# A change to a kernel

A Trainium2 kernel in raw Bass. Each change is traced through the code before it is run; then its result is given, and at the end why.

## The inputs

From the reference program:

~~~python
D_MODEL = 2048
BATCH = 1
SEQ = 512
DEPTH = 1
N_MIXERS = 3
HEAD_DIM = 64
N_HEADS = D_MODEL // HEAD_DIM
BRANCH = N_HEADS * HEAD_DIM
N_KV_A = N_HEADS // 8
KV_A = N_KV_A * HEAD_DIM
WINDOW = 128
BLOCK = 128
NORM_EPS = 1e-6
NEG = -1e30
A_COLS = BRANCH + 2 * KV_A + BRANCH
B_COLS = 4 * BRANCH
C_COLS = 4 * BRANCH + N_HEADS
DEPTH_2 = 2
MEM_TOKENS = 256
EPS = 1e-6
ROPE_THETA = 10000.0
Q_BLOCK = 128
MLA_HEADS = D_MODEL // 256
QK_NOPE_DIM = 128
QK_ROPE_DIM = 64
QK_HEAD_DIM = QK_NOPE_DIM + QK_ROPE_DIM
V_HEAD_DIM = 128
Q_LORA_RANK = D_MODEL // 4
KV_LORA_RANK = D_MODEL // 8
MLA_WIDTH = MLA_HEADS * V_HEAD_DIM
CONV_WIDTH = D_MODEL // 4
CONV_K = 3
MEM_HEADS = 4
MEM_HEAD_DIM = D_MODEL // 16
MEM_WIDTH = MEM_HEADS * MEM_HEAD_DIM
MIX_WIDTH = MLA_WIDTH + CONV_WIDTH + MEM_WIDTH
IN_SPLITS = (Q_LORA_RANK, KV_LORA_RANK, QK_ROPE_DIM, CONV_WIDTH, CONV_WIDTH, CONV_WIDTH, MEM_WIDTH, MIX_WIDTH)
_drawn_inputs = setup_inputs
def setup_inputs(seed=0):
    out = dict(first_inputs(seed))
    for name, value in second_inputs(seed + 1).items():
        if name != "x":
            out[name + "_2"] = value
    return out
def setup_inputs(seed=0):
    import zlib
    import numpy as np
    out = dict(_drawn_inputs(seed))
    spreads = {}
    factors = {'q_norm_g_2': 8.0, 'kv_norm_g_2': 8.0, 'mem_norm_g_2': 8.0, 'post_norm_g_2': 3.068}
    for name, (base, spread) in spreads.items():
        noise = np.random.default_rng([zlib.crc32(name.encode()), seed]).standard_normal(out[name].shape)
        drawn = base * np.exp(spread * noise) if base else spread * noise
        out[name] = __import__('jax').numpy.asarray(drawn.astype(out[name].dtype))
    for name, factor in factors.items():
        out[name] = (out[name] * factor).astype(out[name].dtype)
    return out
~~~

## The kernel

This version passes the check below. Parts that the changes do not touch are left out, as marked.

~~~python
def build(nc, xT, memT, mem, pos, gains, gain_row, sinks, consts, window, w1, w2, out):
    from contextlib import ExitStack
    import numpy as np
    import concourse.bass as bass
    from concourse import mybir
    F32, F32R, I32 = mybir.dt.float32, mybir.dt.float32r, mybir.dt.int32
    ACT = mybir.ActivationFunctionType
    ALU = mybir.AluOpType
    AX = mybir.AxisListType
    P = 128
    D, S, MEM = 2048, 512, 256
    KT, TB, MB = D // P, S // P, MEM // P
# ... lines 13 to 19 left out
    WO, MEMORY, QL, KVL, KPE, CONV, QM, HEAD = 0, 16, 25, 29, 31, 32, 44, 48
# ... lines 21 to 35 left out
    TWO_PI, PI = float(2 * np.pi), float(np.float32(np.pi))
    TURN_A = 6.28125
    TURN_B = float(np.round((TWO_PI - TURN_A) * 2 ** 20) / 2 ** 20)
    TURN_C = TWO_PI - TURN_A - TURN_B
# ... lines 40 to 45 left out
    def chunk2(l, p, i=0, stride=0):
        slot = p % 2
        memory = p // N2 + (p % N2 >= QL)
        n = l * N2 + (N1 + p) + i * stride
        uses = l * (N2 // 2) + (N1 // 2 + p // 2) + i * (stride // 2)
        accs = l * (N2 // 2 - MEMS[slot]) + (N1 // 2 + p // 2 - memory * MEMS[slot]) + i * (stride // 2)
        return Chunk(n, slot, uses, accs, 2)
# ... lines 53 to 87 left out
    with ctx:
# ... lines 89 to 183 left out
        def pair_of(l, q):
            return chunk2(l, WO + 2 * q), chunk2(l, WO + 2 * q + 1), l * NP + (q - Q0)
# ... lines 186 to 243 left out
        def _(sp):
# ... lines 245 to 300 left out
            for l in range(LAYERS):
# ... lines 302 to 315 left out
                for p in range(4, KT):
                    load2(WO + p)
# ... lines 318 to 362 left out
        def _(pool):
# ... lines 364 to 454 left out
            for l in range(LAYERS):
# ... lines 456 to 459 left out
                pool.wait_ge(lo_done, chunk2(l, WO + 1).n + 1)
# ... lines 461 to 499 left out
        def _(pe):
# ... lines 501 to 733 left out
            def out_product(l):
                for t in (2, 3):
                    features(chunk2(l, WO + t), h_hi, h_lo)
                for q in range(Q0, Q1 + 1):
                    out_pair(l, q)
                for t in (KT - 2, KT - 1):
                    features(chunk2(l, WO + t), h_hi, h_lo)
            features_behind_y(0, WO, 0, lambda: values_first(B), 11)
            for l in range(LAYERS):
# ... lines 743 to 883 left out
                if l + 1 < LAYERS:
                    features_behind_y(l, N2 + WO, l * KT + KT, lambda: values_head(l * MLA + MLA, MLA // 2 - 1, 1), 14)
# ... lines 886 to 935 left out
        def _(act):
            def split(c, width=CW):
                act.wait_ge(loaded[c.slot], (c.uses + 1) * 16)
                if c.back is not None:
                    act.wait_ge(chunk_done, c.n + (1 - c.back))
                act.activation(hi[c.slot][:, 0:width], raw[c.slot][:, 0:width], ACT.Copy).then_inc(hi_done, 1)
# ... lines 942 to 1049 left out
            split(chunk2(0, WO + 1))
# ... lines 1051 to 1053 left out
                y_hi_tile(t)
            def t_hi(l, m):
                act.wait_ge(t_sum, (l * 2 + m // 2) * 4 + 4)
                act.activation(t_part(t_parts, m)[:, :, 0, :], t_part(t_raw, m)[:, :, 1, :], ACT.Copy).then_inc(t_high, 1)
            for t in (A, B):
                act.wait_ge(y1, t + 2)
                y_hi_tile(t)
            def reload_residual(l, w):
                slot = w % XR
                act.dma_start(xr[:, tile(slot, 2 * S)], residual[:, col(l), tile(w, 2 * S)]).then_inc(residual_in[slot], 16)
            def output_tile(l, t, slot, c, nxt, width=CW):
                if nxt is not None:
                    split(nxt, width)
                multiplied(c)
                square(acc[c.slot][:, :], t + sq_no(l, POSTN), slot)
                act.activation(g[:, tile(t)], acc[c.slot][:, :], ACT.Copy).then_inc(evacuated[c.slot], 1)
            def m_hi_piece(l, n):
                act.wait_ge(m_normed, l * KT + (n * 2 + 2))
                act.activation(m_hi[:, tile(M_FIRST[n])], m_raw[:, tile(M_FIRST[n])], ACT.Copy).then_inc(m_hi_done, 1)
            def unit_high(c, unit, src, signal):
                act.activation(hi[c.slot][:, unit], src, ACT.Copy).then_inc(signal, 1)
            def first_units(l, q):
                c, d, no = pair_of(l, q)
                w = raw[c.slot]
                act.wait_ge(loaded[c.slot], (c.uses + 1) * 16)
                if q > Q0:
                    act.wait_ge(product_done, (no - 1) * 6 + 6)
                else:
                    act.wait_ge(chunk_done, c.n - 1)
                unit_high(c, UNIT[0], w[:, A11], unit_hi)
                act.wait_ge(chunk_done, c.n - 1)
                act.wait_ge(s_sum, no * 4 + 2)
                unit_high(c, UNIT[1], s_two[:, 0:SU], unit_hi)
                unit_high(c, UNIT[2], s_two[:, SU:2 * SU], unit_hi)
                act.wait_ge(s_sum, no * 4 + 3)
                unit_high(c, UNIT[3], w[:, A21], unit_hi)
            def first_half(l, q):
                c, d, no = pair_of(l, q)
                act.wait_ge(loaded[d.slot], (d.uses + 1) * 16)
                if q > Q0:
                    act.wait_ge(half_done, no)
                else:
                    act.wait_ge(chunk_done, d.n - 1)
                act.activation(hi[d.slot][:, HALF[0]], raw[d.slot][:, HALF[0]], ACT.Copy).then_inc(half_hi, 1)
            def made_square(l, t):
                c = chunk2(l, WO + t)
                act.wait_ge(evacuated[c.slot], c.accs + 1)
                square(g[:, tile(t)], t + sq_no(l, POSTN), t % 2)
            def out_pair(l, q):
                c, d, no = pair_of(l, q)
                w = raw[c.slot]
                act.wait_ge(s_sum, no * 4 + 4)
                act.wait_ge(product_done, no * 6 + 1)
                unit_high(c, UNIT[0], w[:, A11], unit_hi)
                if q > Q0:
                    for t in (2 * q - 2, 2 * q - 1):
                        made_square(l, t)
                act.wait_ge(product_done, no * 6 + 3)
                unit_high(c, UNIT[2], w[:, A12], unit_hi)
                unit_high(c, UNIT[1], w[:, A22], hi_done)
                act.wait_ge(chunk_done, d.n - 1)
                act.activation(hi[d.slot][:, HALF[1]], raw[d.slot][:, HALF[1]], ACT.Copy).then_inc(hi_done, 1)
            def output(l):
                split(chunk2(l, WO + 2))
                output_tile(l, 0, 0, chunk2(l, WO), None)
                output_tile(l, 1, 1, chunk2(l, WO + 1), chunk2(l, WO + 3))
                for m in range(2):
                    t_hi(l, m)
                multiplied(chunk2(l, WO + 2))
                first_units(l, Q0)
                output_tile(l, 2, 0, chunk2(l, WO + 2), None)
                for m in range(2, 4):
                    t_hi(l, m)
                first_half(l, Q0)
                output_tile(l, 3, 1, chunk2(l, WO + 3), None)
                for q in range(Q0, Q1 + 1):
                    out_pair(l, q)
                    if q < Q1:
                        first_units(l, q + 1)
                        first_half(l, q + 1)
                split(chunk2(l, WO + KT - 2))
                for t in (KT - 4, KT - 3):
                    made_square(l, t)
                if l == 0:
                    act.wait_ge(angle_done, 1)
                    act.activation(cs[:, :], cs[:, :], ACT.Sin).then_inc(sin_done, 1)
                split(chunk2(l, WO + KT - 1))
                for n in range(4):
                    m_hi_piece(l, n)
                output_tile(l, KT - 2, 0, chunk2(l, WO + KT - 2), chunk2(l, MEMORY), MW[0])
                for n in range(4, ODD):
                    m_hi_piece(l, n)
                output_tile(l, KT - 1, 1, chunk2(l, WO + KT - 1), None)
            for l in range(LAYERS):
                output(l)
                split_halves(chunk2(l, MEMORY + 1))
                for w in range(XR):
                    reload_residual(l, w)
                split(chunk2(l, MEMORY + 2), MW[2])
                for t in range(KT):
                    if t in SPLIT_AT[:6]:
                        n = 3 + SPLIT_AT.index(t)
                        if n in KEYS:
                            split_halves(chunk2(l, MEMORY + n))
                        else:
                            split(chunk2(l, MEMORY + n), MW[n])
                    if t in SPLIT_AT[6:]:
                        split(chunk2(l, QL + SPLIT_AT[6:].index(t)))
                    act.wait_ge(x_new, l * KT + (t + 1))
                    act.activation(h_hi[:, tile(t)], g[:, tile(t)], ACT.Copy, scale=gn[:, col(l * GN + (GL + PRE + t))])\
                        .then_inc(h_hi_done, 1)
                    if t % 2 == 1:
                        w = t // 2
                        if w in STORE_FIRST:
                            act.dma_start(residual[:, col(l + 1), tile(w, 2 * S)], g[:, tile(w, 2 * S)]).then_inc(stored_first, 16)
                        if w + XR < ODD:
                            reload_residual(l, w + XR)
                    if t == FIRST_SQUARES[1] + 2:
                        for n in range(2):
                            square(g[:, tile(FIRST_SQUARES[n])], sq_no(l, PREN) + n, n)
                for w in STORE_LAST:
                    act.dma_start(residual[:, col(l + 1), tile(w, 2 * S)], g[:, tile(w, 2 * S)]).then_inc(stored, 16)
                def latent(p, t):
                    c = chunk2(l, p)
                    multiplied(c)
                    act.activation(g[:, tile(t)], acc[c.slot][:, :], ACT.Copy).then_inc(evacuated[c.slot], 1)
                def latent_square(t, which, j):
                    c = chunk2(l, QL + j) if which == QN else chunk2(l, KVL + j)
                    act.wait_ge(evacuated[c.slot], c.accs + 1)
                    square(g[:, tile(t)], sq_no(l, which) + j, j % 2)
                def memory_keys(half_, src):
                    act.activation(mk[:, tile(half_)], src, ACT.Copy).then_inc(mk_in, 1)
                split(chunk2(l, QL + 2))
                act.wait_ge(stored_first, (l + 1) * 16 * len(STORE_FIRST))
                latent(QL + 1, MLA + KVRT + 1)
                split(chunk2(l, QL + 3))
                for n in range(2, KT):
                    square(g[:, tile(SQUARES[n])], sq_no(l, PREN) + n, n % 2)
                memory_keys(0, ov[1][:, :])
                memory_keys(1, bank(1))
                act.activation(mv[:, :], sc[:, 1024:2048], ACT.Copy)
                latent(QL + 2, MLA + KVRT + 2)
                split(chunk2(l, KVL))
                for j in range(3):
                    latent_square(MLA + KVRT + j, QN, j)
                latent(QL + 3, MLA + KVRT + 3)
                split(chunk2(l, KVL + 1))
                latent_square(MLA + KVRT + 3, QN, 3)
                act.wait_ge(stored, (l + 1) * 16 * len(STORE_LAST))
                act.wait_ge(r_done, norm_no(l, PREN) + 1)
                act.activation(r_h, bank(1), ACT.Copy).then_inc(r_x_in, 1)
                latent(KVL, MLA)
                latent_square(MLA, KVN, 0)
                split(chunk2(l, KPE))
                latent(KVL + 1, MLA + 1)
                latent_square(MLA + 1, KVN, 1)
                def latent_hi(t, slot, count):
                    act.wait_ge(lat_normed, count)
                    act.activation(m_hi[:, tile(t)], htmp[:, tile(slot)], ACT.Copy).then_inc(lat_hi_done, 1)
                split(chunk2(l, CONV))
                for j in range(QRT):
                    latent_hi(KVRT + j, j % 2, l * 6 + (j + 1))
                act.wait_ge(kr_link, l * 4 + 4)
                for n in range(2):
                    ins = act.activation(kr_hi[64 * n:64 * n + 64, :], rot[0:64, :], ACT.Copy)
                ins.then_inc(kr_hi_done, 1)
                with act.Fori(0, CT // 2) as i:
                    for j in range(6):
                        split(chunk2(l, CONV + j + 1, i, 6))
                split(chunk2(l, QM + 1))
# ... lines 1224 to 1251 left out
                def head(i, j, first=False, last=False):
# ... lines 1253 to 1287 left out
                    if last:
                        split(chunk2(l, N2 + WO))
# ... lines 1290 to 1306 left out
                split(chunk2(l, N2 + WO + 1))
# ... lines 1308 to 1333 left out
        def _(dve):
            def split(c, width=CW):
                dve.wait_ge(hi_done, c.n + 1)
                dve.tensor_tensor(lo[c.slot][:, 0:width], raw[c.slot][:, 0:width], hi[c.slot][:, 0:width].bitcast(F32),
                                  ALU.subtract).then_inc(lo_done, 1)
# ... lines 1339 to 1513 left out
                split(chunk1(PAIR1 + 2, i))
                softmax_front(i)
                if not first:
                    y_first(i - 1)
                softmax_back(i)
                gate_first(i, zc)
            def y_lo_tile(t, count):
                dve.wait_ge(y_hi_done, count)
                dve.tensor_tensor(h_lo[:, tile(t)], g[:, tile(t)], h_hi[:, tile(t)].bitcast(F32),
                                  ALU.subtract).then_inc(y_done, 1)
            dve.wait_ge(window_in, 32)
            pair(0, True)
            dve.wait_ge(x_stored, 16)
            with dve.Fori(1, A) as i:
                pair(i, False)
            split(q_b)
            q(A, q_a)
            split(z_a)
            softmax_front(A)
            y_first(A - 1)
            softmax_back(A, lambda: q_scaled(q_b))
            q_low(B)
            split(z_b)
            softmax_front(B)
            softmax_back(B)
            split(wo_first)
            def y_while_a():
                for t in range(3):
                    y_lo_tile(t, t + 1)
            def y_while_b():
                for t in range(4, 10):
                    y_lo_tile(t, t + 1)
                dve.wait_ge(values1, A + 2)
                y_half(A, 0)
                y_lo_tile(10, 11)
                y_half(A, 1).then_inc(y1, 1)
                y_lo_tile(11, 12)
                dve.wait_ge(y1, A + 2)
            gate_first(A, z_a, y_while_a)
            dve.wait_ge(sg_done, A + 1)
            y_lo_tile(3, 4)
            gate_first(B, z_b, y_while_b)
            for t in (12, 13):
                y_lo_tile(t, t + 1)
            def t_lo(l, m):
                dve.wait_ge(t_high, l * 4 + (m + 1))
                dve.tensor_tensor(t_part(t_parts, m)[:, :, 1, :], t_part(t_raw, m)[:, :, 1, :], t_part(t_parts, m)[:, :, 0, :].bitcast(F32),
                                  ALU.subtract).then_inc(t_low, 1)
            y_first(B)
            for t in (A, B):
                y_lo_tile(t, t + 1)
            split(chunk2(0, WO + 1))
            def y_lo_tiles(before, nxt, last, split_at=KT, weights_at=KT, weights=None):
                for t in range(AHEAD - 1, KT):
                    if t == split_at:
                        split(nxt)
                    if t == weights_at:
                        weights()
                    if t == KT - 1:
                        last()
                    y_lo_tile(t, before + (t + 1))
                if split_at == KT:
                    split(nxt)
            def m_normed_piece(l, n):
                w = M_FIRST[n]
                if n % 2 == 0:
                    dve.wait_ge(m_in[n // 2], l * 16 + 16)
                for j in range(2):
                    x = tile(w * 2 + j, MEM)
                    normed(m_raw[:, x], m_raw[:, x], gn[:, col(l * KT + (w * 2 + j) + MEMG)], r_mem[:, :]).then_inc(m_normed, 1)
            def m_lo_piece(l, n):
                part = tile(M_FIRST[n])
                dve.wait_ge(m_hi_done, l * ODD + (n + 1))
                dve.tensor_tensor(m_lo[:, part], m_raw[:, part], m_hi[:, part].bitcast(F32), ALU.subtract).then_inc(m_done, 1)
            rope = Links(rope_link, 0)
            ang, kf, tmp = cs[:, :], zt[:, :], dg[:, :]
            def angle_start():
                dve.wait_ge(pos_in, 16)
                rope.then(dve.tensor_copy(ang, posi[:, :]))
                rope.then(dve.tensor_scalar(ang, ang, cst[:, FREQ:FREQ + 1], None, ALU.mult))
# ... lines 1594 to 1602 stand in the diff
                rope.then(dve.tensor_tensor(ang, ang, tmp, ALU.add))
            def angle_end():
                below_pi = float(np.nextafter(np.float32(np.pi), np.float32(0)))
                dve.tensor_scalar(ang, ang, below_pi, -below_pi, ALU.min, ALU.max).then_inc(angle_done, 1)
            def angles(q):
# ... lines 1608 to 1620 stand in the diff
                else:
                    dve.wait_ge(hi_done, c.n + 1)
                dve.tensor_tensor(lo[c.slot][:, unit], src, hi[c.slot][:, unit].bitcast(F32), ALU.subtract).then_inc(signal, 1)
            def half_low(d, n, no):
                if n == 0:
                    dve.wait_ge(half_hi, no + 1)
                else:
                    dve.wait_ge(hi_done, d.n + 1)
                part = HALF[n]
                dve.tensor_tensor(lo[d.slot][:, part], raw[d.slot][:, part], hi[d.slot][:, part].bitcast(F32), ALU.subtract)\
                    .then_inc((half_lo, lo_done)[n], 1)
            def fold(to, b):
                dve.tensor_reduce(to, bank(b).rearrange("p (s n) -> p n s", s=2), AX.X, ALU.add).then_inc(folded, 1)
            def first_unit_lows(l, q, n):
                c, d, no = pair_of(l, q)
                unit, src = ((UNIT[0], raw[c.slot][:, A11]), (UNIT[1], s_two[:, 0:SU]), (UNIT[2], s_two[:, SU:2 * SU]),
                             (UNIT[3], raw[c.slot][:, A21]))[n]
                unit_low(c, unit, src, no * 6 + n + 1, unit_lo)
            def out_pair(l, q):
                c, d, no = pair_of(l, q)
                w = raw[c.slot]
                more = q < Q1
                dve.wait_ge(product_done, no * 6 + 1)
                if no > 0:
                    dve.wait_ge(fixes, no * 5)
                fold(p1[:, :], 1)
                dve.wait_ge(product_done, no * 6 + 2)
                fold(p16[:, :], 2)
                unit_low(c, UNIT[0], w[:, A11], no * 6 + 5, unit_lo)
                dve.wait_ge(product_done, no * 6 + 3)
                fold(p15[:, :], 3)
                unit_low(c, UNIT[2], w[:, A12], no * 6 + 6, unit_lo)
                unit_low(c, UNIT[1], w[:, A22], None, lo_done)
                half_low(d, 1, no)
                if l == 0:
                    angles(q)
                dve.wait_ge(product_done, no * 6 + 4)
                fold(fix[1][:, TILES:S], 2)
                dve.wait_ge(product_done, no * 6 + 5)
                fold(fix[0][:, 0:TILES], 1)
                dve.wait_ge(product_done, no * 6 + 6)
                fold(fix[0][:, TILES:S], 3)
                if more:
                    first_unit_lows(l, q + 1, 0)
                dve.wait_ge(chunk_done, c.n + 1)
                fold(fix[1][:, 0:TILES], 2)
                if more:
                    first_unit_lows(l, q + 1, 1)
                    first_unit_lows(l, q + 1, 2)
                dve.wait_ge(half_done, no + 1)
                dve.wait_ge(folded, no * 7 + 7)
                dve.wait_ge(fixes, no * 5 + 4)
                dve.tensor_tensor(g[:, tile(2 * q)], acc[c.slot][:, :], fix[0][:, :], ALU.add).then_inc(evacuated[c.slot], 1)
                if more:
                    first_unit_lows(l, q + 1, 3)
                    half_low(pair_of(l, q + 1)[1], 0, no + 1)
                else:
                    split(chunk2(l, WO + KT - 2))
                dve.wait_ge(chunk_done, d.n + 1)
                dve.wait_ge(fixes, no * 5 + 5)
                dve.tensor_tensor(g[:, tile(2 * q + 1)], acc[d.slot][:, :], fix[1][:, :], ALU.add).then_inc(evacuated[d.slot], 1)
            def output(l):
                split(chunk2(l, WO + 2))
                split(chunk2(l, WO + 3))
                for m in range(2):
                    t_lo(l, m)
                for n in range(4):
                    first_unit_lows(l, Q0, n)
                for m in range(2, 4):
                    t_lo(l, m)
                if l == 0:
                    angle_start()
                half_low(pair_of(l, Q0)[1], 0, pair_of(l, Q0)[2])
# ... lines 1694 to 1699 stand in the diff
                        m_lo_piece(l, n - 1)
                    if n == 4:
                        split(chunk2(l, MEMORY), MW[0])
                m_lo_piece(l, ODD - 1)
                if l == 0:
                    dve.wait_ge(sin_done, 1)
                    rope.then(dve.tensor_scalar(cs[:, :], cs[:, :], cst[:, SIGN:SIGN + 1], None, ALU.mult))
            dve.wait_ge(r_mem_done, 1)
            def x_scaled(t, l):
                normed(g[:, tile(t)], g[:, tile(t)], gn[:, col(l * KT + (t + POST))], bank(0)).then_inc(scaled, 1)
            for l in range(LAYERS):
                output(l)
                split_halves(chunk2(l, MEMORY + 1), l * HALVED + 1)
                for c in (chunk2(l, QL), chunk2(l, QL + 1)):
                    dve.wait_ge(evacuated[c.slot], c.accs)
                token_norm(norm_no(l, POSTN), norm_links(l, POSTN), l * 4 + 2, D)
                split(chunk2(l, MEMORY + 2), MW[2])
                dve.wait_ge(r_done, norm_no(l, POSTN) + 1)
                def x_sum(t):
                    slot, loads = loads_of(l, t // 2)
                    dve.wait_ge(scaled, l * KT + (t + 1))
                    dve.wait_ge(residual_in[slot], loads * 16)
                    dve.tensor_tensor(g[:, tile(t)], g[:, tile(t)], xr[:, tile(2 * slot + t % 2)], ALU.add).then_inc(x_new, 1)
                def h_low(t):
                    dve.wait_ge(h_hi_done, l * KT + (KT + t + 1))
                    dve.scalar_tensor_tensor(h_lo[:, tile(t)], g[:, tile(t)], gn[:, col(l * GN + (GL + PRE + t))],
                                             h_hi[:, tile(t)].bitcast(F32), ALU.mult, ALU.subtract).then_inc(h_done, 1)
                x_scaled(0, l)
                for t in range(KT):
                    if t + 1 < KT:
                        x_scaled(t + 1, l)
                    x_sum(t)
                    if t > 0:
                        h_low(t - 1)
                    if t in SPLIT_AT[:6]:
                        n = 3 + SPLIT_AT.index(t)
                        if n in KEYS:
                            split_halves(chunk2(l, MEMORY + n), l * HALVED + (KEYS.index(n) + 1))
                        else:
                            split(chunk2(l, MEMORY + n), MW[n])
                    if t in SPLIT_AT[6:]:
                        split(chunk2(l, QL + SPLIT_AT[6:].index(t)))
                h_low(KT - 1)
                def add_square(n):
                    dve.wait_ge(squared, sq_no(l, PREN) + (n + 1))
                    dve.wait_ge(added, sq_no(l, PREN) + (n + 2))
                    dve.tensor_tensor(sqacc[:, :], sqacc[:, :], sq[:, tile(n % 2)], ALU.add).then_inc(added, 1)
                dve.wait_ge(squared, sq_no(l, PREN) + 2)
                dve.tensor_tensor(sqacc[:, :], sq[:, 0:S], sq[:, S:2 * S], ALU.add).then_inc(added, 2)
                first = chunk2(l, QL)
                dve.wait_ge(stored_first, (l + 1) * 16 * len(STORE_FIRST))
                dve.wait_ge(chunk_done, first.n + 1)
                dve.tensor_copy(g[:, tile(MLA + KVRT)], acc[first.slot][:, :]).then_inc(evacuated[first.slot], 1)
                split(chunk2(l, QL + 2))
                split(chunk2(l, QL + 3))
                for n in range(2, KT):
                    add_square(n)
                split(chunk2(l, KVL))
                link = norm_links(l, PREN)
                token_norm(norm_no(l, PREN), link, l * 4 + 3, D)
                dve.tensor_copy(r_rows, r)
                dve.tensor_scalar(r_scale, r, MEM_SCALE, None, ALU.mult)
                dve.tensor_scalar(r_minus, r, -MEM_SCALE, None, ALU.mult)
                link.then(dve.tensor_tensor(r_sq, r, r, ALU.mult))
                split(chunk2(l, KVL + 1))
                def latents(first, tiles, gain, r_b, before):
                    for n in range(tiles):
                        if before + n >= 2:
                            dve.wait_ge(lat_done, l * 6 + (before + n - 1))
                        normed(htmp[:, tile(n % 2)], g[:, tile(MLA + first + n)], gn[:, col(l * GN + (GL + gain + n))], r_b)\
                            .then_inc(lat_normed, 1)
                        dve.wait_ge(lat_hi_done, l * 6 + (before + n + 1))
                        x = tile(first + n)
                        dve.tensor_tensor(l_lo[:, x], htmp[:, tile(n % 2)], m_hi[:, x].bitcast(F32),
                                          ALU.subtract).then_inc(lat_done, 1)
                latent_norm(norm_no(l, QN), norm_links(l, QN), l * 4 + 4, QRT * P)
                split(chunk2(l, KPE))
                split(chunk2(l, CONV))
                dve.wait_ge(r_done, norm_no(l, QN) + 1)
                for j in range(QRT):
# ... lines 1780 to 1878 left out
                def head(i, j, first=False, last=False):
# ... lines 1880 to 1943 left out
                    if last:
                        split(chunk2(l, N2 + WO))
# ... lines 1946 to 1970 left out
                y_lo_tiles(l * KT + KT, chunk2(l, N2 + WO + 1), lambda: y_head(l * MLA + MLA, KT - 1),
# ... lines 1972 to 2012 left out
def kernel(**inputs):
# ... lines 2014 to 2017 left out
    P, D, S, MEM, KT = 128, 2048, 512, 256, 16
# ... lines 2019 to 2049 left out
    for l in range(2):
# ... lines 2051 to 2063 left out
        for h in range(8):
# ... lines 2065 to 2067 left out
            parts = [q, chunk(ukv[:, 256 * h:256 * h + P])]
            if h % 2 == 0:
                parts.append(chunk(np.concatenate([ukv[:, 256 * n + P:256 * (n + 1)] for n in (h, h + 1)], axis=1)))
            parts.append(np.zeros((P, KT * P - sum(x.shape[1] for x in parts)), q.dtype))
            out.append(np.concatenate(parts, axis=1))
# ... lines 2073 to 2110 left out
~~~

## The check

Each version is built for the chip and then run in the instruction-level simulator with its race detector on. The run must end, and the outputs must be finite and agree with the reference within bounds. A version can fail by a data race, a semaphore race, a deadlock, NaN or inf, wrong values, a read of memory that it has not written, or a refusal by the build. The simulator fills memory that was never written with NaN and refuses most reads of bytes that still belong to an earlier tile. The race detector takes semaphore waits and drains, with what follows from them, as order. Queue order serves between TensorE's matmuls and transposes, except in the row-tile case below; on another engine it does not order a compute instruction's write after an earlier compute instruction's read, whatever the distance. It also counts as data races, when nothing orders them, two engines on one PSUM bank and 32-partition quadrant, reads included; two matmuls from different row tiles of one tiling mode into one bank and quadrant; and two Pool instructions in which different Q7 cores both read or both write the same 16 partitions, the cores being counted from each operand's start partition. A wait on an engine's compute instruction covers its earlier compute instructions. Most reads of SBUF or PSUM bytes last written under another tensor's name are refused, padding included.

## Change 1, to the kernel above

~~~diff
--- before.py
+++ after.py
@@ -1594,9 +1594,10 @@
             def angle_turns():
                 rope.then(dve.tensor_scalar(turns[:, :], ang, 1 / TWO_PI, None, ALU.mult))
                 rope.then(dve.tensor_copy(kf, turns[:, :]))
-            def angle_less_turns():
-                for part in (TURN_A, TURN_B, TURN_C):
+            def angle_less_turns(parts):
+                for part in parts:
                     rope.then(dve.scalar_tensor_tensor(ang, kf, -part, ang, ALU.mult, ALU.add))
+            def angle_phase():
                 rope.then(dve.tensor_scalar(ang, ang, cst[:, PHASE:PHASE + 1], None, ALU.add))
             def angle_within(op, past, turn):
                 rope.then(dve.tensor_scalar(tmp, ang, past, turn, op, ALU.mult))
@@ -1608,13 +1609,13 @@
                 if q == 2:
                     angle_turns()
                 elif q == 3:
-                    angle_less_turns()
+                    angle_less_turns((TURN_A,))
                 elif q == 4:
-                    angle_within(ALU.is_gt, PI, -TWO_PI)
+                    angle_less_turns((TURN_B,))
                 elif q == 5:
-                    angle_within(ALU.is_lt, -PI, TWO_PI)
+                    angle_less_turns((TURN_C,))
                 elif q == 6:
-                    angle_end()
+                    angle_phase()
             def unit_low(c, unit, src, count, signal):
                 if count is not None:
                     dve.wait_ge(unit_hi, count)
@@ -1694,6 +1695,10 @@
                 for q in range(Q0, Q1 + 1):
                     out_pair(l, q)
                 split(chunk2(l, WO + KT - 1))
+                if l == 0:
+                    angle_within(ALU.is_gt, PI, -TWO_PI)
+                    angle_within(ALU.is_lt, -PI, TWO_PI)
+                    angle_end()
                 for n in range(ODD):
                     m_normed_piece(l, n)
                     if n > 0:
~~~

### Trace

1. The hunks, in order.
 - Hunk 1: `angle_less_turns` takes `parts`. The PHASE add moves into a new `angle_phase`. Buffers `ang` (= `cs`) and `kf` (= `zt`), semaphore `rope_link`.
 - Hunk 2: `angles(q)` now does turns at q=2, TURN_A at 3, TURN_B at 4, TURN_C at 5 and PHASE at 6. The two `angle_within` calls and `angle_end` leave it.
 - Hunk 3: in the DVE's `output`, for l == 0, the two `angle_within` calls and `angle_end` run after `split(chunk2(l, WO + KT - 1))`. They touch `ang`, `tmp` (= `dg`), `rope_link` and `angle_done`.

2. Hunk 1, arithmetic. The old sequence was A, B, C, then PHASE, inside one call at q=3. The new one is A at 3, B at 4, C at 5, PHASE at 6, then the range folds and the clamp. `kf` is written at q=2 and last read at q=5. The order of operations on `ang` is the same, each but the clamp still passing through `rope.then`. Values do not change. All names used (`TURN_A`, `cst[:, PHASE:PHASE + 1]`) exist before the call.

3. Hunk 2, which q values occur. `out_product` on PE handles tiles 2, 3 singly, then pairs Q0..Q1, then tiles 14, 15 (KT = 16). The ACT side makes squares of tiles `2 * q - 2, 2 * q - 1` and at the end of `KT - 4, KT - 3` = 12, 13, so Q1 = 6. Q0 = 2, since `pair_of` gives chunks `WO + 2 * q` and tile 4 follows tile 3. Every branch of `angles` therefore runs once at l = 0. Is `kf` in `zt` overwritten between q=2 and q=5? The printed DVE lines in `out_pair` write `p1`, `p16`, `p15`, `fix`, `lo` and `g`, not `zt`. Other engines' writes of `zt` fall partly in unprinted lines, and nothing is concluded from them.

4. Hunk 3, who waits on `angle_done`. On ACT, `output` has, after the pair loop:
 `split(chunk2(l, WO + KT - 2))`, the two `made_square`, then `if l == 0: act.wait_ge(angle_done, 1)`, the Sin with `sin_done`, and only then `split(chunk2(l, WO + KT - 1))`.
 On DVE the new order is: pair loop (whose last pass includes `split(chunk2(l, WO + KT - 2))`), then `split(chunk2(l, WO + KT - 1))`, then `angle_end`, the printed line that increments `angle_done`.
 Question: does the DVE's split depend on something that ACT does only after its wait?

5. The DVE split begins with `dve.wait_ge(hi_done, c.n + 1)`. For l = 0, `chunk2` gives n = N1 + p, and WO = 0, so chunk WO + 15 has n = N1 + 15 and the wait needs hi_done >= N1 + 16.
 ACT's increments: each `split` adds 1. In `out_pair`, the `UNIT[1]` activation signals `hi_done` and the `HALF[1]` activation signals `hi_done`, which is 2 per pair for 2 chunks. `first_units` signals `unit_hi` and `first_half` signals `half_hi`, so neither adds to `hi_done`.
 Count from the state after chunk WO + 1, hi_done = N1 + 2: splits of WO+2 and WO+3 give N1 + 4; five pairs give N1 + 14; split of WO + 14 gives N1 + 15. ACT then stands at `act.wait_ge(angle_done, 1)`. The missing increment comes from the split of WO + 15, which is behind that wait.

6. Could the base of the count be off by one, so that N1 + 16 is already reached? The DVE's earlier split of WO + 14 waits for N1 + 15, and it must mean that chunk's own high part; a surplus would let every split read `hi` too early. The one-per-chunk accounting of step 5 agrees with this.
 Could the DVE pass by another route? Its stream is in order, and `angle_end` follows the split in program order. The DVE waits for `hi_done`, ACT waits for `angle_done`, and each increment stands behind the other's wait. In the version before, `angle_end` ran inside `out_pair` at q = 6, ahead of this split, so the wait was met.

7. Remaining places. `angle_end` carries no explicit wait on the last `rope.then`; `Links` itself is in unprinted lines. `tmp` in `dg` gains no earlier writer. At l = 1 neither the ACT wait nor the new block exists, but that layer is never reached.

8. Forecast. The circular wait between ACT at `angle_done` and DVE at `hi_done` = N1 + 16 is closed by printed lines and holds on every schedule, in the first layer. No printed line shows a race or a bad value ahead of it. The run should stop with ACT and DVE waiting on each other, and the other engines starving behind them.

Verdict before the run: it deadlocks (chance of passing: 2 in 100).

### Result

The version deadlocked.

~~~text
DeadlockException: Deadlock detected!
simulate(): machine quiescent with 18 timeline(s) still parked — deadlock:
  core 0 I-10150: parked on SemWait { wait: SyncWait { sync_type: semaphore, id: 188, ant_name: Some("angle_done"), wait_mode: sem_ge_imm, wait_value: Some(1), wait_reg: None }, receive_overhead_ns: 8 }
  core 0 I-1039: parked on SemWait { wait: SyncWait { sync_type: semaphore, id: 154, ant_name: Some("squared"), wait_mode: sem_ge_imm, wait_value: Some(15), wait_reg: None }, receive_overhead_ns: 8 }
  core 0 I-12350: parked on SemWait { wait: SyncWait { sync_type: semaphore, id: 148, ant_name: Some("hi_done"), wait_mode: sem_ge_imm, wait_value: Some(52), wait_reg: None }, receive_overhead_ns: 7 }
[cut]
~~~

## Trying a fix

Steps 4 to 6 find it: ACT is parked at `angle_done` >= 1, and the `hi_done` >= 52 wait is likely the DVE's, with N1 = 36. The message is cut. `angle_end` must precede the DVE's split of `WO + KT - 1`; moving the block keeps ACT's order.

~~~diff
--- before.py
+++ after.py
@@ -1695,9 +1695,9 @@
                 for q in range(Q0, Q1 + 1):
                     out_pair(l, q)
-                split(chunk2(l, WO + KT - 1))
                 if l == 0:
                     angle_within(ALU.is_gt, PI, -TWO_PI)
                     angle_within(ALU.is_lt, -PI, TWO_PI)
                     angle_end()
+                split(chunk2(l, WO + KT - 1))
                 for n in range(ODD):
                     m_normed_piece(l, n)
~~~

`angle_end` then needs only the pair loop, whose last `hi_done` wait, for chunk `WO + KT - 2`, is met before ACT's Sin. ACT passes `angle_done`, splits `WO + KT - 1`, and the DVE's wait for 52 is met. The order on `ang` and the number of `rope.then` calls are unchanged. The remaining risk is that `zt`, read until q = 5, or `dg`, written after the pairs, has another user in left-out lines; that seems unlikely. Chance of passing: 90 in 100.

The patched version passed the check.

The pass confirms that with the block ahead of the DVE's split the wait cycle is gone; it was not run on a chip. The patch cures the fault and keeps the spread steps, giving up only the split ahead of the folds. "`angle_end` must precede" is too strong: by the printed lines ACT's split could instead go ahead of its `angle_done` wait. That other users of `zt` or `dg` are unlikely was a guess at left-out lines.

## Why change 1 failed

The deciding rule is in the code's order: each engine runs its stream in order and a wait blocks all behind it, so two engines whose missing increments stand behind each other's waits never move. Before the change `angle_end` ran at q == 6 inside `out_pair`, ahead of this split. A chip would hang too: the Trainium skill's page on debugging hangs lists unsatisfiable semaphore waits as a cause (not run).

The trace in hindsight. Steps 4 and 5 decided it, and both hold: the DVE's new order set against ACT's, then the count that leaves ACT one increment short of the DVE's wait.

Step 6 inferred the base from one increment per chunk, since the definition of N1 is left out; the patched version, which changes only the order of the block and the split, passes, as that inference predicts.

Step 3 left `zt` open, and step 7 left `Links` open. Step 7's remark that `dg` gains no earlier writer follows from the diff, which only moves the writes of `tmp` later; whether a later use of `dg` overlaps them it did not ask. The patched version keeps `kf`'s longer life and still writes `tmp` after the pairs, and the simulator reports no fault there.

To carry over. When a signalling block moves later on one engine past a wait, list what its consumer issues after waiting for that signal, and check that none of it is an increment which the moved-past wait needs, directly or through another engine.
